# Two-layer transformer forward pass with mixed attention streams and feed-forward blocks

A Trainium2 kernel in raw Bass, and a series of changes to it. Each change is traced through the code, then its result is given.

The sync queue loads `x` and streams weight chunks into staging slots. ACT splits each chunk into a float32r high part and DVE subtracts to obtain the low part, counted by `hi_done` and `lo_done`. PE transposes the activations into turn banks of PSUM, ACT copies out their high parts, DVE subtracts out their low parts, and PE then accumulates high by high, high by low and low by high products in PSUM banks 0 to 3. Attention heads run as slots between weight chunks, using one bank each for queries and keys, logits, turned probabilities and outputs. Every engine follows its own program, and counted semaphores such as `turned`, `turn_hi`, `turn_lo`, `chunk_used` and `x_ready` order the engines against each other.

## The inputs

The reference program's inputs, by name, type and shape:

~~~text
x: float32 [1, 256, 1024]
ab_w_in: float32 [1, 1024, 1440]
ab_q_norm: float32 [1, 384]
ab_w_uq: float32 [1, 384, 768]
ab_kv_norm: float32 [1, 256]
ab_w_ukv: float32 [1, 256, 1024]
ab_sinks: float32 [1, 8]
ab_w_out: float32 [1, 1024, 1024]
cd_w_in: float32 [1, 1024, 3080]
cd_b_forget: float32 [1, 8]
cd_rel_bias: float32 [1, 320, 8]
cd_w_out: float32 [1, 1024, 1024]
ln1_g: float32 [2, 1024]
ln1_b: float32 [2, 1024]
ffn_w_gate: float32 [2, 1024, 2816]
ffn_w_up: float32 [2, 1024, 2816]
ffn_w_down: float32 [2, 2816, 1024]
ln2_g: float32 [2, 1024]
ln2_b: float32 [2, 1024]
mem_2: float32 [1, 256, 1024]
norm_g_2: float32 [1, 1024]
mem_norm_g_2: float32 [1, 1024]
final_norm_g_2: float32 [1024]
w_in_2: float32 [1, 1024, 9472]
w_mem_kv_2: float32 [1, 1024, 1024]
gmlp_ln_g_2: float32 [1, 768]
w_spatial_2: float32 [1, 6, 128, 128]
b_spatial_2: float32 [1, 6, 128]
w_branch_a_2: float32 [1, 768, 1024]
w_branch_b_2: float32 [1, 768, 1024]
w_branch_c_2: float32 [1, 512, 1024]
w_out_2: float32 [1, 1024, 1024]
~~~

## The kernel

This version passes the check below. Parts that the changes do not touch are left out, as marked.

~~~python
from collections import namedtuple
from contextlib import ExitStack
import numpy as np
import concourse.bass as bass
from concourse import mybir
F32 = mybir.dt.float32
F32R = mybir.dt.float32r
ACT = mybir.ActivationFunctionType
ALU = mybir.AluOpType
P = 128
TT = 2
S = TT * P
D = 1024
CH = 64
MASKED = -1e30
HALF_D = D // 2
MLA_H, MLA_NOPE, MLA_ROPE, MLA_V = 8, 64, 32, 64
MLA_D = MLA_NOPE + MLA_ROPE
Q_RANK, KV_RANK = 384, 256
SWA_H, SWA_KV, HD = 8, 2, 64
FOX_H = CK_H = 8
AB_W = Q_RANK + KV_RANK + MLA_ROPE + SWA_H * HD + 2 * SWA_KV * HD
CD_W = 3 * FOX_H * HD + FOX_H + 3 * CK_H * HD
FF = 2816
ALPHA = 4 ** 0.25
LN_EPS, RMS_EPS = 1e-5, 1e-6
REL, REL_PITCH = 320, 384
MOBA_H, XA_H, HD2 = 6, 4, 128
AW, BW, CW = MOBA_H * HD2, 6 * 128, XA_H * HD2
ROT2 = 16
NS = 4
SLOT = 1024
WS = 2 * NS
TAIL = 4
# ... lines 35 to 49 left out
GEMMS, CHUNKS = plan_gemms()
WIDE = [g.name for g in GEMMS.values() if g.n == D]
WIDTH = [g.kp * g.n for g in GEMMS.values() for _ in range(g.steps * g.kc // g.kp)]
# ... lines 53 to 60 left out
TURNS = plan_turns()
def turned_at(names, t, k):
    if isinstance(names, tuple):
        return turned_at(names[k // 4], t, k % 4)
    name = names
    kc, g0 = TURNS[name]
    return g0 + 1 + (k // 2 if name[0] == "h" else t * -(-kc // 4) + k // 4)
AFTER_NORM = ("up0", "cd_in", "up1", "in_a")
# ... lines 69 to 87 left out
W_SLOT, FREED_BY = plan_slots()
# ... lines 89 to 100 left out
STAGE, STAGE_USE, STAGE_LAST = plan_stages()
LEAD = NS
# ... lines 103 to 107 left out
STREAMS = {"l0": (0, 16), "l1": (16, 32), "moba": (32, 38), "xa": (38, 42)}
L1_SLOTS = {11: 0, 12: 1, 13: 2, 14: 3, 15: 4, 16: 5, 17: 6, 18: 7, 20: 8, 21: 9, 22: 10, 25: 11, 26: 12, 27: 13}
def paired(h):
    return h < 8 or 16 <= h < 32
# ... lines 112 to 118 left out
MEM_K, MEM_V, TAB = 0, 1024, 2048
# ... lines 120 to 122 left out
EXTRA = 5120
ARENA = 14144
def view(base, offset, dims):
    return bass.AP(tensor=base.tensor, offset=base.offset + offset, ap=[base.ap[0]] + [list(d) for d in dims])
def build_program(nc, d, out):
    with ExitStack() as ctx:
        def sb(name, shape, dt=F32):
            return ctx.enter_context(nc.sbuf_tensor(name, shape, dt))
        def sem(name):
            return ctx.enter_context(nc.semaphore(name))
# ... lines 133 to 144 left out
        fox_rows = nc.dram_tensor("fox_rows", [FOX_H, S], F32, kind="Internal").ap()
# ... lines 146 to 169 left out
        psum = ctx.enter_context(nc.psum_tensor("psum", [P, 8, 512], F32))
        TURN_BANKS = {"cq": (2, 3), "ckv": (2, 3), "o0a": (0, 1), "o1a": (0, 1)}
        QK_BANK, LOGIT_BANK, PT_BANK, O_BANK = 4, 5, 6, 7
        def turn_bank(name, g):
            return psum[:, TURN_BANKS.get(name, (4, 5))[g % 2], :]
        def turn_parts(name, tiles):
            kc, g0 = TURNS[name]
            per = -(-kc // 4)
            return [(g0 + t * per + q, t, 4 * q, min(4, kc - 4 * q)) for t in tiles for q in range(per)]
# ... lines 179 to 192 left out
        constants_set = sem("constants_set")
        mla_ready, moba_ready = sem("mla_ready"), sem("moba_ready")
        f_abs, f_ln, log_f_ready, cum_ready, cum_copied = (sem("f_abs"), sem("f_ln"), sem("log_f_ready"),
                                                           sem("cum_ready"), sem("cum_copied"))
        rel_ready, wsp_ready = sem("rel_ready"), sem("wsp_ready")
        fox_stored, fox_spread, fox_masked = sem("fox_stored"), sem("fox_spread"), sem("fox_masked")
        key_twice = sem("key_twice")
        vn_ready, mixed, gated_b = sem("vn_ready"), sem("mixed"), sem("gated_b")
        y_ready, stored, final_sum = sem("y_ready"), sem("stored"), sem("final_sum")
        loads = ["x0", "x0b", "x1", "ident", "mem_g", "mem", "gains", "rope", "swa", "masks", "heads", "ln0", "ln1", "ln2",
                 "ln3",
                 "rel", "cum", "norm_g", "gmlp_g", "final_g", "wsp", "bsp"]
        loaded = {n: sem(f"loaded_{n}") for n in loads}
        def cols(at, width):
            return arena[:, at:at + width]
        def region(at, width):
            return arena[:, at:at + TT * width].rearrange("p (t n) -> p t n", t=TT)
        mem_x, o0 = region(O0, D), region(O0, D)
        mem_k, mem_v = region(MEM_K, CW), region(MEM_V, CW)
# ... lines 212 to 226 left out
        SWA_AT = Q_RANK + KV_RANK + MLA_ROPE
        SWA_GROUP = (2 + SWA_H // SWA_KV) * HD
        FOX_AT = FOX_H
        CK_AT = FOX_AT + 3 * FOX_H * HD
# ... lines 231 to 271 left out
        def w_hi(c, at, n):
            s = W_SLOT[c]
            return base_hi[:, s, at:at + n] if s < NS else extra_hi[:, s - NS, at:at + n]
# ... lines 275 to 277 left out
        def stage_of(c, w):
            s = STAGE[c]
            return stage[:, s, 0:w] if s < NS else late_stage[s // 2 % 2][:, s % 2, 0:w]
        def read(name, steps):
            u = GEMMS[name].u0 + steps - 1
            return acc_free[u % 2], TT * (u // 2 + 1)
        block = ctx.enter_context(nc.Block())
        @block.sync
        def _(sp):
            def load_x(t, at, n, name):
                sp.dma_start(x[:, t, at:at + n], d["x"][t * P:(t + 1) * P, at:at + n]).then_inc(loaded[name], 16)
            sp.dma_start(ident[:, :], d["ident"]).then_inc(loaded["ident"], 16)
            load_x(0, 0, HALF_D, "x0")
            def load_chunk(g, n):
                c = g.c0 + n
                if STAGE_LAST[c] >= 0:
                    sp.wait_ge(lo_done, STAGE_LAST[c] + 1)
                sp.dma_start(stage_of(c, WIDTH[c]), d["w_" + g.name][n]).then_inc(staged[STAGE[c]], 16)
            for g in GEMMS.values():
                if g.name[:2] == "up":
                    users = GEMMS["ukv" if g.name == "up0" else "down0"]
                    sp.wait_ge(chunk_used, users.c0 + users.steps * users.kc // users.kp)
                if g.name == "up1":
                    sp.wait_ge(max_ready, 24)
                for n in range(g.steps * g.kc // g.kp):
                    load_chunk(g, n)
                    if g.c0 + n == 0:
                        load_x(0, HALF_D, HALF_D, "x0b")
                    if g.c0 + n == NS - 1:
                        load_x(1, 0, D, "x1")
            for t in range(TT):
                for j in range(2):
                    cut = slice(j * 512, (j + 1) * 512)
                    sp.wait_ge(rms_done, 9 + 2 * t + j)
                    sp.dma_start(out[t * P:(t + 1) * P, cut], a2_out(t)[:, cut]).then_inc(stored, 16)
            sp.wait_ge(stored, 16 * 2 * TT)
        @block.gpsimd
        def _(pool):
            def load(name, dst, src):
                pool.dma_start(dst, src).then_inc(loaded[name], 16)
            def row(src, n):
                return bass.AP(tensor=src.tensor, offset=src.offset, ap=[[0, P], [1, n]])
            pool.memset(no_mask[:, :], 0.0).then_inc(constants_set, 1)
            pool.wait_ge(hi_done, 2)
            load("mem_g", row_g[:, :], row(d["mem_norm_g"], D))
            load("mem", mem_x, d["mem"].rearrange("(t p) n -> p t n", t=TT))
            load("gains", gains, row(d["gains"], Q_RANK + KV_RANK))
            load("heads", head_par[:, :, :].rearrange("p a h -> p (a h)"), row(d["head_par"], 16))
            pool.wait_ge(hi_done, 2 * NS)
            load("swa", table, d["swa"])
            load("rope", rope[:, :, :, :], d["rope"])
            pool.wait_ge(hi_done, 3 * NS)
            load("masks", masks[:, :, :], d["masks"])
            load("ln0", ln_par[:, :, :].rearrange("p a n -> p (a n)"),
# ... lines 332 to 334 left out
            load("wsp", wsp[:, :, :], d["wsp"])
            pool.wait_ge(loaded["wsp"], 16)
            pool.affine_select(out=wsp[:, :, :], in_=wsp[:, :, :], compare_op=ALU.is_ge, fill=0.0, base=0,
                               pattern=[[0, 6], [1, P]], channel_multiplier=-1).then_inc(wsp_ready, 1)
            pool.wait_ge(head_done, STREAMS["l0"][1])
            rel = d["rel"]
            for h in range(0, CK_H, 2):
                if h:
                    pool.wait_ge(pool_step, h)
                for at, keys in ((0, P), (P, S)):
                    load("rel", probs_t[:, :, at:at + keys],
                         bass.AP(tensor=rel.tensor, offset=h * REL_PITCH, ap=[[1, P], [REL_PITCH, 2], [1, keys]]))
                pool.wait_ge(loaded["rel"], 16 * (h + 2))
                for at, keys in ((0, P), (P, S)):
                    pool.tensor_scalar(table[:, h:h + 2, at:at + keys],
# ... lines 350 to 369 left out
            for k in range(1, 4):
                pool.wait_ge(x_ready, 2 * TT * k)
                if k == 1:
                    load("cum", cum_tri, d["cum"])
# ... lines 374 to 382 left out
        def _(pe):
            def turn(name, src, ready, tiles=range(TT)):
                for part in turn_parts(name, tiles):
                    turn_part(part, name, src, ready)
            def turn_tile(name, src, t, ready, count):
                for q, part in enumerate(turn_parts(name, [t])):
                    turn_part(part, name, tile_of(src), [(ready, count + q)])
            def turn_part(part, name, src, ready):
                g, t, k0, w = part
                for s, v in ready:
                    pe.wait_ge(s, v)
                if g >= 2:
                    pe.wait_ge(turn_lo, g - 1)
                for k in range(w):
                    last = pe.transpose(turn_bank(name, g)[:, k * P:(k + 1) * P], src(k0 + k, t), ident[:, :])
                last.then_inc(turned, 1)
            def step(g, j, hi, lo, k0=0, turned_by=None, between=None, second=None, late_part=None):
                u, cps = g.u0 + j, g.kc // g.kp
                pair = u % 2
                passes = [(t,) for t in range(TT)] if second else [tuple(range(TT))]
                for tiles in passes:
                    if second:
                        second(tiles[0])
                    if u >= 2:
                        pe.wait_ge(acc_free[pair], 2 * (u // 2) - (tiles == (0,)))
                    for m in range(cps):
                        n = j * cps + m
                        c = g.c0 + n
                        if late_part and tiles[0] == 0 and m == 1:
                            late_part()
                        for kk in range(g.kp):
                            k = m * g.kp + kk
                            wh, wl = w_hi(c, kk * g.n, g.n), w_lo(c, kk * g.n, g.n)
                            for t in tiles:
                                turn_of = turned_by is not None and j == 0 and turned_at(turned_by, t, k)
                                acc = psum[:, 2 * pair + t, 0:g.n]
                                ah, al = hi[:, k0 + k, t * P:(t + 1) * P], lo[:, k0 + k, t * P:(t + 1) * P]
                                pe.wait_ge(hi_done, c + 1)
                                if turn_of:
                                    pe.wait_ge(turn_hi, turn_of)
                                pe.matmul(acc, ah, wh, start=(k == 0), stop=False)
                                pe.wait_ge(lo_done, c + 1)
                                pe.matmul(acc, ah, wl, start=False, stop=False)
                                if turn_of:
                                    pe.wait_ge(turn_lo, turn_of)
                                last = pe.matmul(acc, al, wh, start=False, stop=(k == g.kc - 1))
                        if tiles[-1] == 1:
                            last.then_inc(chunk_used, 1)
                            if between and n in between:
                                between[n]()
            def gemm(name, hi, lo, k0=0, turned_by=None, between=None, second=None, first=0, late_part=None):
                g = GEMMS[name]
                for j in range(first, g.steps):
                    step(g, j, hi, lo, k0, turned_by, between, second=second if j == 0 else None,
                         late_part=late_part if j == 0 else None)
            def wide(name, hi, lo, turned_by, k0=0, between=None, head=0, second=None, first_turn=None):
                g = GEMMS[name]
                apart = not head and g.kc > TAIL
                if second is None:
                    pe.wait_ge(acc_free[g.u0 % 2], 2 * (g.u0 // 2))
                if isinstance(turned_by, tuple):
                    pe.wait_ge(turn_lo, turned_at(turned_by, 1, 0))
                spans = [(0, head)] if head else []
                spans += [(k, k + 1) for k in range(head, g.kc - TAIL)]
# ... lines 447 to 502 left out
            def first_steps(name, turn_name, norm, between):
                g = GEMMS[name]
                cps = g.kc // g.kp
                def free(j, t):
                    u = g.u0 + j
                    pe.wait_ge(acc_free[u % 2], 2 * (u // 2) - 1 + t)
                def operands(j, t, k):
                    return (psum[:, 2 * ((g.u0 + j) % 2) + t, 0:g.n], g.c0 + j * cps + k // g.kp, k % g.kp * g.n,
                            xt_hi[:, k, t * P:(t + 1) * P], xt_lo[:, k, t * P:(t + 1) * P])
                def by_hi(j, t, chunks):
                    ks = range(chunks[0] * g.kp, (chunks[-1] + 1) * g.kp)
                    for k in ks:
                        acc, c, at, ah, al = operands(j, t, k)
                        pe.wait_ge(hi_done, c + 1)
                        pe.wait_ge(turn_hi, turned_at(turn_name, t, k))
                        pe.matmul(acc, ah, w_hi(c, at, g.n), start=(k == 0), stop=False)
                    for k in ks:
                        acc, c, at, ah, al = operands(j, t, k)
                        pe.wait_ge(turn_lo, turned_at(turn_name, t, k))
                        pe.matmul(acc, al, w_hi(c, at, g.n), start=False, stop=False)
                def by_lo(j, t, m):
# ... lines 524 to 529 left out
                        if between and j * cps + m in between:
                            between[j * cps + m]()
                first, last = turn_parts(turn_name, [0])
                turn_part(last, turn_name, tile_of(x), [(x_ready, 4 * norm + 2)])
                free(0, 0)
                by_hi(0, 0, (0, 1))
                by_hi(0, 0, (2, 3))
                free(1, 0)
                by_hi(1, 0, (0, 1, 2, 3))
                for m in range(cps):
                    by_lo(0, 0, m)
                first, last = turn_parts(turn_name, [1])
                turn_part(first, turn_name, tile_of(x), [(x_ready, 4 * norm + 3)])
                turn_part(last, turn_name, tile_of(x), [(x_ready, 4 * norm + 4)])
                free(0, 1)
                by_hi(0, 1, (0, 1))
                by_hi(0, 1, (2, 3))
                for m in range(cps):
                    by_lo(0, 1, m)
                free(1, 1)
                for m in range(cps):
                    by_lo(1, 0, m)
# ... lines 552 to 626 left out
                        nk = S if t else n0
                        acc = psum[:, LOGIT_BANK, t * n0:t * n0 + nk]
                        p0, b = (h % 2 * HD if paired(h) else 0), qk_buffer(h)
                        last = pe.matmul(acc, qk_t[p0:p0 + hd.dim, b, t * P:(t + 1) * P],
                                         qk_t[p0:p0 + hd.dim, b, S:S + nk], start=True, stop=True)
                    last.then_inc(logits_ready, 1)
            def slots(stream, *numbers):
                return lambda: [slot(stream, s) for s in numbers]
            tile_of = lambda m, at=0: (lambda k, t: m[:, t, at + k * P:at + (k + 1) * P])
            pe.wait_ge(constants_set, 3)
            for _ in range(3):
                pe.matmul(psum[:, O_BANK, 0:S], no_mask[:, 0:P], no_mask[:, :], start=True, stop=True)
            pe.wait_ge(loaded["ident"], 16)
            def heads_banks(name):
                pe.wait_ge(turn_lo, TURNS[name][1])
            def turn_queries():
                pe.wait_ge(*read("ab_in", 2))
                turn("cq", tile_of(proj0), [(rms_done, 4)])
            def keep_busy(n):
                for _ in range(n):
                    pe.matmul(psum[:, O_BANK, 0:S], no_mask[:, 0:P], no_mask[:, :], start=True, stop=True)
            def first_input(t):
                if t == 1:
                    turn("x0", tile_of(x), [(loaded["x1"], 16)], [1])
                    return
                turn_part(turn_parts("x0", [0])[0], "x0", tile_of(x), [(loaded["x0"], 16)])
                keep_busy(2)
            def second_input():
                turn_part(turn_parts("x0", [0])[1], "x0", tile_of(x), [(loaded["x0b"], 16)])
            gemm("ab_in", xt_hi, xt_lo, 0, "x0",
                 {7: lambda: turn("mem", tile_of(mem_x), [(rms_done, 1)], [0]),
                  8: lambda: turn("mem", tile_of(mem_x), [(rms_done, 2)], [1]),
                  9: turn_queries,
                  10: lambda: [heads_banks("cq"), slot("l0", 0), turn("ckv", tile_of(proj0, Q_RANK), [(rms_done, 6)])],
                  11: slots("l0", 1)},
                 second=first_input, late_part=second_input)
            pe.wait_ge(turn_lo, turned_at("ckv", 1, 1))
            gemm("uq", ht_hi, ht_lo, 8, "cq", {n: slots("l0", 2 + n) for n in range(3)})
            gemm("ukv", ht_hi, ht_lo, 11, "ckv", {n: slots("l0", 5 + n) for n in range(2)})
            gemm("mem_k", ht_hi, ht_lo, 0, None, {n: slots("l0", 7 + n) for n in range(4)})
            def first_results(name, src, heads, free):
                pe.wait_ge(*free)
                turn(name, tile_of(src), [(head_done, heads)])
            gemm("mem_v", ht_hi, ht_lo, 0, None,
                 {0: slots("l0", 11), 1: lambda: [slot("l0", 12), first_results("o0a", o0, 8, read("mem_k", 1))],
# ... lines 672 to 682 left out
            def cumulate():
                pe.wait_ge(log_f_ready, 1)
                pe.wait_ge(loaded["cum"], 16)
                for t in range(TT):
                    last = pe.matmul(psum[0:FOX_H, O_BANK, 0:S], log_f[:, 3, t, :], cum_tri[:, t, :],
# ... lines 688 to 706 left out
            def mix(groups):
                for g in groups:
# ... lines 709 to 713 left out
                    pe.matmul(psum[:, PT_BANK + g % 2, 0:S].rearrange("p (t n) -> p t n", t=TT), wsp[:, g, :],
                              b2[:, :, BW + g * P:BW + (g + 1) * P], start=True, stop=True).then_inc(mixed, 1)
            gemm("in_c", xt_hi, xt_lo, 0, None,
                 {0: lambda: turn("a", tile_of(a2), [(head_done, 38)], [0]),
# ... lines 718 to 736 left out
        def _(act):
# ... lines 738 to 748 left out
            def split_to(c):
                while done["chunks"] < min(c, CHUNKS):
                    split_hi(done["chunks"])
                    done["chunks"] += 1
            def gemm(name, evacuate=None, between=None, after=()):
                g = GEMMS[name]
                cps = g.kc // g.kp
                for j in range(g.steps):
                    for n in range(j * cps, (j + 1) * cps):
                        done["due"] = ahead(g.c0 + n)
                        if evacuate is not None and n == (j + 1) * cps - 1:
                            for s, v in after if j == 0 else ():
                                act.wait_ge(s, v)
                            pair = (g.u0 + j) % 2
                            act.wait_ge(chunk_used, g.c0 + n + 1)
                            for t in range(TT):
                                evacuate(j, t, psum[:, 2 * pair + t, :]).then_inc(acc_free[pair], 1)
                        if between and n in between:
                            between[n]()
                        split_to(done["due"])
            def turn(name, hi, k0=0, tiles=range(TT)):
                for part in turn_parts(name, tiles):
                    turn_part(part, name, hi, k0)
            def turn_part(part, name, hi=xt_hi, k0=0):
                g, t, k, w = part
                act.wait_ge(turned, g + 1)
                act.copy(hi[:, k0 + k:k0 + k + w, t * P:(t + 1) * P],
                         turn_bank(name, g)[:, 0:w * P].rearrange("p (k n) -> p k n", k=w)).then_inc(turn_hi, 1)
            def turn_scaled(part, name="x2"):
                g, t, k, w = part
                act.wait_ge(loaded["norm_g"], 16)
                act.wait_ge(turned, g + 1)
                for n in range(w):
                    last = act.activation(xt_hi[:, k + n, t * P:(t + 1) * P], turn_bank(name, g)[:, n * P:(n + 1) * P],
                                          ACT.Copy, scale=norm_g[:, k + n:k + n + 1])
                last.then_inc(turn_hi, 1)
            def turn_hidden(layer, j, dst):
                name = f"h{layer}"
                g = TURNS[name][1] + j
                act.wait_ge(turned, g + 1)
                act.copy(dst, turn_bank(name, g).rearrange("p (k n) -> p k n", k=2)).then_inc(turn_hi, 1)
            def wide(name, between=None, beyond=0):
                g = GEMMS[name]
                for k in range(g.kc):
                    done["due"] = min(ahead(g.c0 + k), g.c0 + g.kc + beyond)
                    if between and k in between:
                        between[k]()
                    split_to(done["due"])
            def slot(stream, s):
                lo_h, hi_h = STREAMS[stream]
                h = lo_h + s - 2
                if lo_h <= h < hi_h:
                    hd = head_of(h)
                    w = 4 * P if hd.full else 3 * P
                    act.wait_ge(p_turned, h + 1)
                    if h >= 2:
                        act.wait_ge(pv_ready, h - 1)
                    act.copy(probs_t[:, h % 2, 0:w], psum[:, PT_BANK, 0:w]).then_inc(p_copied, 1)
                split_to(done["due"])
                h = lo_h + s - 1
                if lo_h <= h < hi_h:
                    hd = head_of(h)
                    n0, b = keys0(hd), h % 4
                    act.wait_ge(max_ready, h + 1)
                    if hd.sink is not None:
                        act.activation(soft[:, b, 3, :], soft[:, b, 1, :], ACT.Exp,
                                       bias=head_par[:, 0, hd.sink:hd.sink + 1])
                    for t in range(TT):
                        p = probs[:, h % 2, t * n0:t * n0 + (S if t else n0)]
                        last = act.activation(p, p, ACT.Exp, bias=soft[:, b, 1, t:t + 1],
                                              accum_out=soft[:, b, 2, t:t + 1])
                    last.then_inc(exp_ready, 1)
            def slots(stream, *numbers):
                return lambda: [slot(stream, s) for s in numbers]
            def rms(k, src, junk, n, ready, tiles=range(TT)):
                for t in tiles:
                    for s, v in ready(t) if callable(ready) else ready:
                        act.wait_ge(s, v)
                    settle(act.activation(junk, src(t), ACT.Square, accum_out=rms_st[:, k, 0, t:t + 1]))
                    act.activation(rms_st[:, k, 1, t:t + 1], rms_st[:, k, 0, t:t + 1], ACT.Sqrt, scale=1.0 / n,
                                   bias=eps[:, 1:2]).then_inc(rms_sd, 1)
            def deviation(k, t, which_eps=0):
                act.wait_ge(ln_var, TT * k + t + 1)
                act.activation(ln_st[:, k, 28 + t:29 + t], ln_st[:, k, 25 + 2 * t:26 + 2 * t], ACT.Sqrt,
                               bias=eps[:, which_eps:which_eps + 1]).then_inc(ln_sd, 1)
            def norm_and_turn(k, name):
                act.preload_act_table(ACT.Sqrt)
                deviation(k, 0)
                turn(name, xt_hi, 0, [0])
                split_to(done["chunks"] + 2)
                deviation(k, 1)
                split_to(done["chunks"] + 2)
                turn(name, xt_hi, 0, [1])
            def copy_to(dst):
                return lambda j, t, acc: act.copy(*dst(j, t, acc))
            def up(layer):
                g = GEMMS[f"up{layer}"]
                cps = g.kc // g.kp
                act.preload_act_table(ACT.Silu)
                for j in range(g.steps):
                    for m in range(cps):
                        split_to(ahead(g.c0 + j * cps + m))
                        if m == 1 and j:
                            turn_hidden(layer, j - 1, ht_hi[:, 2 * j - 2:2 * j, :])
                    pair = (g.u0 + j) % 2
                    act.wait_ge(chunk_used, g.c0 + (j + 1) * cps)
                    for t in range(TT):
                        act.activation(u_tile[:, j % 2, t, :], psum[:, 2 * pair + t, 0:256], ACT.Silu
                                       ).then_inc(silu_ready, 1)
            def down(layer):
                wide(f"down{layer}", {1: lambda: turn_hidden(layer, 10, ht_hi[:, 20:22, :])}, TAIL)
            act.preload_act_table(ACT.Sqrt)
            first, last = turn_parts("x0", [0])
            turn_part(first, "x0")
            split_to(1)
            turn_part(last, "x0")
            split_to(NS)
            turn("x0", xt_hi, 0, [1])
            def memory_norm():
                act.wait_ge(constants_set, 3)
                rms(0, lambda t: mem_x[:, t, :], arena[:, Q0:Q0 + D], D, [(loaded["mem"], 16)])
            def low_rank_norms():
                rms(1, lambda t: proj0[:, t, 0:Q_RANK], arena[:, K0:K0 + Q_RANK], Q_RANK, [read("ab_in", 2)])
                rms(2, lambda t: proj0[:, t, Q_RANK:Q_RANK + KV_RANK], arena[:, K0:K0 + KV_RANK], KV_RANK, [])
            def first_slot():
                act.wait_ge(loaded["heads"], 16)
                slot("l0", 0)
            gemm("ab_in", copy_to(lambda j, t, acc: (proj0[:, t, j * 480:(j + 1) * 480], acc[:, 0:480])),
# ... lines 877 to 907 left out
            norm_and_turn(2, "f1")
            up(1)
            down(1)
            act.preload_act_table(ACT.Sqrt)
            deviation(3, 0)
            for part in turn_parts("x2", [0]):
                turn_scaled(part)
            h_junk = probs[:, :, :].rearrange("p b n -> p (b n)")
            rms(3, lambda t: x[:, t, :], h_junk, D, lambda t: [(x_ready, 14 + 2 * t)], [0])
            split_to(done["chunks"] + 2)
            deviation(3, 1)
            split_to(done["chunks"] + 2)
            for part in turn_parts("x2", [1]):
                turn_scaled(part)
            rms(3, lambda t: x[:, t, :], h_junk, D, lambda t: [(x_ready, 14 + 2 * t)], [1])
            root = lambda t: rms_st[:, 3, 2, t:t + 1]
            act.wait_ge(rms_done, 8)
            def pieces(dst, gate_from):
                def evacuate(j, t, acc, n=512):
                    at = j * 512
                    cut = min(max(gate_from - at, 0), n)
# ... lines 929 to 940 left out
            def gate(j, t, acc):
                return act.activation(sig[:, t, j * 512:(j + 1) * 512], acc, ACT.Sigmoid, scale=root(t))
            act.wait_ge(x_ready, 16)
            gemm("gate_a", gate, {s: slots("xa", s) for s in range(7)})
            gemm("branch_a", None, {0: lambda: turn("b", ht_hi, 6, [0]), 1: lambda: turn("b", ht_hi, 6, [1]),
# ... lines 946 to 957 left out
            for t in range(TT):
                for j, junk in enumerate((B2, B2 + 512)):
                    act.wait_ge(x_ready, 16 + 2 * t + j + 1)
                    act.activation(arena[:, junk:junk + 512], x[:, t, j * 512:(j + 1) * 512], ACT.Square,
                                   accum_out=rms_st[:, 4, j, t:t + 1]).then_inc(final_sum, 1)
# ... lines 963 to 966 left out
        def _(dve):
            done = {"chunks": 0, "steps": 0}
            def settle(ins):
                done["steps"] += 1
                ins.then_inc(dve_step, 1)
                dve.wait_ge(dve_step, done["steps"])
            def split_lo(c):
                w = WIDTH[c]
                dve.wait_ge(hi_done, c + 1)
                dve.tensor_tensor(w_lo(c, 0, w), stage_of(c, w), w_hi(c, 0, w).bitcast(F32), ALU.subtract
                                  ).then_inc(lo_done, 1)
            def split_to(c):
                while done["chunks"] < min(c, CHUNKS):
                    split_lo(done["chunks"])
                    done["chunks"] += 1
            def gemm(name, evacuate=None, between=None):
                g = GEMMS[name]
                cps = g.kc // g.kp
                for j in range(g.steps):
                    for n in range(j * cps, (j + 1) * cps):
                        if evacuate is not None and n == (j + 1) * cps - 1:
                            u = g.u0 + j
                            dve.wait_ge(chunk_used, g.c0 + n + 1)
                            for t in range(TT):
                                evacuate(j, t, psum[:, 2 * (u % 2) + t, 0:g.n], acc_free[u % 2],
                                         2 * (u // 2) + t + 1)
                        if between and n in between:
                            between[n]()
                        split_to(ahead(g.c0 + n))
            def turn(name, hi, lo, k0=0, tiles=range(TT)):
                for part in turn_parts(name, tiles):
                    turn_part(part, hi, lo, k0, name)
            def turn_part(part, hi, lo, k0, name):
                g, t, k, w = part
                dst = (slice(None), slice(k0 + k, k0 + k + w), slice(t * P, (t + 1) * P))
                dve.wait_ge(turn_hi, g + 1)
                if name == "x2":
                    for n in range(w):
                        dst = (slice(None), k + n, slice(t * P, (t + 1) * P))
                        last = dve.scalar_tensor_tensor(lo[dst], turn_bank(name, g)[:, n * P:(n + 1) * P],
                                                        norm_g[:, k + n:k + n + 1], hi[dst].bitcast(F32),
                                                        ALU.mult, ALU.subtract)
                    last.then_inc(turn_lo, 1)
                    return
                dve.tensor_tensor(lo[dst], turn_bank(name, g)[:, 0:w * P].rearrange("p (k n) -> p k n", k=w),
                                  hi[dst].bitcast(F32), ALU.subtract).then_inc(turn_lo, 1)
            def turn_hidden(layer, j, at):
                name = f"h{layer}"
                g = TURNS[name][1] + j
                dve.wait_ge(turn_hi, g + 1)
                dve.tensor_tensor(ht_lo[:, at, :], turn_bank(name, g).rearrange("p (k n) -> p k n", k=2),
                                  ht_hi[:, at, :].bitcast(F32), ALU.subtract).then_inc(turn_lo, 1)
            def wide(name, between=None, beyond=0):
                g = GEMMS[name]
                for k in range(g.kc):
                    if between and k in between:
                        between[k]()
                    split_to(min(ahead(g.c0 + k), g.c0 + g.kc + beyond))
# ... lines 1025 to 1033 left out
            def slot(stream, s):
                lo_h, hi_h = STREAMS[stream]
                h = lo_h + s
                if lo_h <= h < hi_h and not (paired(h) and h % 2):
                    dim = P if paired(h) else head_of(h).dim
                    dve.wait_ge(qk_turned, turns_of(h))
                    if last_user(h) >= 0:
                        dve.wait_ge(logits_ready, last_user(h) + 1)
                    dve.tensor_copy(qk_t[0:dim, qk_buffer(h), :], psum[0:dim, QK_BANK, :]).then_inc(qk_copied, 1)
                h = lo_h + s - 3
                if lo_h <= h < hi_h:
                    hd = head_of(h)
                    dve.wait_ge(pv_ready, h + 1)
                    dv = hd.v(0).shape[-1]
                    for t in range(TT):
                        o, r = psum[:, O_BANK, t * dv:(t + 1) * dv], soft[:, h % 4, 4, t:t + 1]
                        if hd.gate is None:
                            last = dve.tensor_scalar(hd.out(t), o, r, None, ALU.mult)
                        else:
                            last = dve.scalar_tensor_tensor(hd.out(t), o, r, hd.gate(t), ALU.mult, ALU.mult)
                    last.then_inc(head_done, 1)
                h = lo_h + s - 2
                if lo_h <= h < hi_h:
                    hd = head_of(h)
                    b = h % 4
                    dve.wait_ge(exp_ready, h + 1)
                    if hd.sink is not None:
                        settle(dve.tensor_tensor(soft[:, b, 2, :], soft[:, b, 2, :], soft[:, b, 3, :], ALU.add))
                    settle(dve.reciprocal(soft[:, b, 4, :], soft[:, b, 2, :]))
                h = lo_h + s - 1
                if lo_h <= h < hi_h:
                    hd = head_of(h)
                    n0, b = keys0(hd), h % 4
                    if h == 16 or h == 20:
                        dve.wait_ge(fox_masked, 2 if h == 16 else 4)
                    if h == 24:
                        dve.wait_ge(rel_ready, 2)
                    dve.wait_ge(logits_ready, h + 1)
                    if h >= 2:
                        dve.wait_ge(p_turned, h - 1)
                    for t in range(TT):
                        at, nk = t * n0, S if t else n0
                        added = no_mask[:, 0:nk] if hd.mask is None else hd.mask[:, at:at + nk]
                        last = dve.tensor_tensor_reduce(probs[:, h % 2, at:at + nk], psum[:, LOGIT_BANK, at:at + nk],
                                                        added, hd.scale, -3e38, ALU.add, ALU.max,
                                                        soft[:, b, 0, t:t + 1])
                    settle(last)
                    if hd.sink is None:
                        last = dve.tensor_scalar(soft[:, b, 1, :], soft[:, b, 0, :], -1.0, None, ALU.mult)
                    else:
                        last = dve.tensor_scalar(soft[:, b, 1, :], soft[:, b, 0, :],
                                                 head_par[:, 0, hd.sink:hd.sink + 1], -1.0, ALU.max, ALU.mult)
                    last.then_inc(max_ready, 1)
            def slots(stream, *numbers):
                return lambda: [slot(stream, s) for s in numbers]
            def rms(k, src, dst, gain, tiles=range(TT)):
                for t in tiles:
                    dve.wait_ge(rms_sd, TT * k + t + 1)
                    settle(dve.reciprocal(rms_st[:, k, 2, t:t + 1], rms_st[:, k, 1, t:t + 1]))
                    dve.scalar_tensor_tensor(dst(t), src(t), rms_st[:, k, 2, t:t + 1], gain, ALU.mult, ALU.mult
                                             ).then_inc(rms_done, 1)
            def statistics(k, t, n, part):
                return dve.bn_stats(ln_st[:, k, 12 * t + 6 * n:12 * t + 6 * n + 6], part)
            def variance(k, t):
                dve.bn_aggr(ln_st[:, k, 24 + 2 * t:26 + 2 * t], ln_st[:, k, 12 * t:12 * t + 12]).then_inc(ln_var, 1)
                dve.wait_ge(ln_var, TT * k + t + 1)
            def deviate(k, t, m, gain, first=True):
                r = ln_st[:, k, 30 + t:31 + t]
                if first:
# ... lines 1103 to 1114 left out
            def norm_tile(k, t):
                dve.wait_ge(loaded[f"ln{k}"], 16)
                r = ln_st[:, k, 30 + t:31 + t]
                for j in range(2):
# ... lines 1119 to 1124 left out
                    dve.scalar_tensor_tensor(part, part, r, ln_par[:, 1, j * 512:(j + 1) * 512],
                                             ALU.mult, ALU.add).then_inc(x_ready, 1)
            def norm_and_turn(k, projection, name):
                g = GEMMS[projection]
# ... lines 1129 to 1141 left out
            def rotate(a, b, cos, sin, tmp):
# ... lines 1143 to 1147 left out
                settle(dve.tensor_tensor(b, tmp(2), tmp(3), ALU.add))
            def angles(n, heads):
                return view(rope[:, n, :, :], 0, [[16, TT], [0, heads], [1, 16]])
            def up(layer):
# ... lines 1152 to 1154 left out
                for j in range(g.steps):
# ... lines 1156 to 1159 left out
                    pair = (g.u0 + j) % 2
                    for t in range(TT):
                        dve.wait_ge(silu_ready, silus + 2 * j + t + 1)
                        dve.tensor_tensor(h_tile[:, j % 2, t, :], u_tile[:, j % 2, t, :],
                                          psum[:, 2 * pair + t, 256:512], ALU.mult).then_inc(acc_free[pair], 1)
            def down(layer):
                wide(f"down{layer}", {1: lambda: turn_hidden(layer, 10, slice(20, 22))}, TAIL)
            dve.memset(eps[:, 0:1], LN_EPS).then_inc(constants_set, 1)
            dve.memset(eps[:, 1:2], RMS_EPS).then_inc(constants_set, 1)
            first, last = turn_parts("x0", [0])
            turn_part(first, xt_hi, xt_lo, 0, "x0")
            split_to(1)
            turn_part(last, xt_hi, xt_lo, 0, "x0")
            split_to(NS)
            turn("x0", xt_hi, xt_lo, 0, [1])
            def memory_norm():
                dve.wait_ge(loaded["mem_g"], 16)
                rms(0, lambda t: mem_x[:, t, :], lambda t: mem_x[:, t, :], row_g[:, :])
            def copy_key(g):
                dve.wait_ge(*read("ab_in", 2 + g))
                at = SWA_AT + g * SWA_GROUP
                dve.tensor_copy(twice_k[:, :, g, :].rearrange("p t (a n) -> p t a n", a=2),
                                view(proj0[:, 0, at:at + HD], 0, [[AB_W, TT], [0, 2], [1, HD]])
                                ).then_inc(key_twice, 1)
            def first_slot():
                dve.wait_ge(loaded["swa"], 16)
                dve.wait_ge(loaded["heads"], 16)
                slot("l0", 0)
            def low_rank_norms():
                dve.wait_ge(loaded["gains"], 16)
                rms(1, lambda t: proj0[:, t, 0:Q_RANK], lambda t: proj0[:, t, 0:Q_RANK], gains[:, 0:Q_RANK])
                rms(2, lambda t: proj0[:, t, Q_RANK:Q_RANK + KV_RANK], lambda t: proj0[:, t, Q_RANK:Q_RANK + KV_RANK],
                    gains[:, Q_RANK:])
            def mla_keys():
                dve.wait_ge(loaded["rope"], 16)
                tmp = lambda n: arena[:, K0 + 512 + n * 64:K0 + 512 + n * 64 + TT * 16].rearrange(
                    "p (t h n) -> p t h n", t=TT, h=1)
# ... lines 1197 to 1215 left out
            gemm("ukv", None, {0: mla_queries, 1: slots("l0", 6)})
            dve.wait_ge(loaded["masks"], 16)
            gemm("mem_k", None, {n: slots("l0", 7 + n) for n in range(4)})
            gemm("mem_v", None, {0: slots("l0", 11), 1: lambda: [slot("l0", 12), turn("o0a", xt_hi, xt_lo)],
# ... lines 1220 to 1237 left out
            def copy_cumulated():
                dve.wait_ge(cum_ready, 1)
                dve.tensor_copy(cum_k[0:FOX_H, :], psum[0:FOX_H, O_BANK, 0:S]).then_inc(cum_copied, 1)
            gemm("cd_in", None, {4: forget_abs, 5: forget_log, 7: copy_cumulated,
                                 **{n: slots("l1", s) for n, s in L1_SLOTS.items()},
# ... lines 1243 to 1366 left out
def kernel(**inputs):
# ... lines 1368 to 1405 left out
    d = {n: nc.dram_tensor(f"in_{n}", m.shape, mybir.dt.from_np(m.dtype), kind="ExternalInput").ap()
         for n, m in arrays.items()}
    out = nc.dram_tensor("out_x", (S, D), F32, kind="ExternalOutput").ap()
# ... lines 1409 to 1412 left out
~~~

## The check

Each version is built for the chip and then run in the instruction-level simulator with its race detector on. The run must end, and the outputs must be finite and agree with the reference within bounds. A version can fail by a data race (a PSUM bank conflict among them), a semaphore race, a deadlock, NaN or inf, wrong values, a read of memory that it has not written, or a refusal by the build. The simulator fills memory that was never written with NaN and refuses most reads of bytes that still belong to an earlier tile.

## Change 1, to the kernel above

~~~diff
--- before.py
+++ after.py
@@ -536,10 +536,11 @@
                 by_hi(0, 0, (2, 3))
                 free(1, 0)
                 by_hi(1, 0, (0, 1, 2, 3))
+                first, last = turn_parts(turn_name, [1])
                 for m in range(cps):
                     by_lo(0, 0, m)
-                first, last = turn_parts(turn_name, [1])
-                turn_part(first, turn_name, tile_of(x), [(x_ready, 4 * norm + 3)])
+                    if m == 1:
+                        turn_part(first, turn_name, tile_of(x), [(x_ready, 4 * norm + 3)])
                 turn_part(last, turn_name, tile_of(x), [(x_ready, 4 * norm + 4)])
                 free(0, 1)
                 by_hi(0, 1, (0, 1))
~~~

In `first_steps`, the first group of tile 1 transposes moves from after the loop of `by_lo(0, 0, m)` calls into that loop, following `m == 1`. Two things are to be checked: whether the `x_ready` and `turn_lo` waits in `turn_part` can be met without the later `by_lo` matmuls, and whether the turn bank being overwritten has been read by both ACT and DVE.

DVE raises `x_ready` in `norm_tile` once per 512 columns, so `4 * norm + 3` marks the first half of tile 1. That half needs `deviation(k, 1)`, which on ACT follows tile 0's turns and two splits. PE issued tile 0's transposes earlier, and `by_hi(1, 0, (0, 1, 2, 3))` has already waited for `hi_done` through both steps' chunks. `by_lo(0, 0, 2)` and `by_lo(0, 0, 3)` extend unfinished sums of tile 0 whose weights tile 1 still needs, so they free nothing for this chain. With g = g0 + 2 the `turn_lo` wait is for g0 + 1, which the second loop of `by_hi(0, 0, ...)` already awaited.

Outside the names in `TURN_BANKS`, groups alternate between banks 4 and 5, so group g0 + 2 overwrites group g0. DVE subtracts group g0 after `turn_hi` shows ACT's copy done, then raises `turn_lo` to g0 + 1, so both reads have ended. The open sums lie in banks 0 to 3; the Trainium skill's page "PSUM — Partial Sum Buffer" confines a start's clearing to its own bank.

Verdict: it passes the check.

Result: the version passed the check.

## Change 2, to the kernel above

~~~diff
--- before.py
+++ after.py
@@ -659,7 +659,7 @@
                   9: turn_queries,
                   10: lambda: [heads_banks("cq"), slot("l0", 0), turn("ckv", tile_of(proj0, Q_RANK), [(rms_done, 6)])],
                   11: slots("l0", 1)},
-                 second=first_input, late_part=second_input)
+                 second=lambda t: turn("x0", tile_of(x), [(loaded[f"x{t}"], 16)], [t]))
             pe.wait_ge(turn_lo, turned_at("ckv", 1, 1))
             gemm("uq", ht_hi, ht_lo, 8, "cq", {n: slots("l0", 2 + n) for n in range(3)})
             gemm("ukv", ht_hi, ht_lo, 11, "ckv", {n: slots("l0", 5 + n) for n in range(2)})
~~~

The `ab_in` call on PE drops `late_part` and transposes all of each `x0` tile in `second`, waiting on `loaded["x0"]` or `loaded["x1"]` at 16. Two things are to be checked: whether the wait before tile 0 covers the DMA that fills `x[:, 0, HALF_D:]`, and whether the ACT and DVE order of `turn_part` and `split_to(1)` can proceed with PE's new order.

Tile 0 of `x` arrives by two DMAs. `load_x(0, 0, HALF_D, "x0")` fills columns 0 to 511 and raises `loaded["x0"]` to 16. `load_x(0, HALF_D, HALF_D, "x0b")`, issued after chunk 0, fills columns 512 to 1023 and raises `loaded["x0b"]`. The new `turn` runs both parts of tile 0 under `loaded["x0"]` at 16. Its second part has k0 = 4, so `tile_of(x)` reads columns 512 to 1023 while PE has waited for nothing on `loaded["x0b"]`. The Trainium skill's page "DMA: Bandwidth & Descriptors" gives the completion semaphore as the only ordering of a DMA's data. The transposes can read the second half while it is being written: a data race in `x`.

The order of ACT and DVE itself holds. PE puts the two groups into banks 4 and 5 before the first `ab_in` matmul. ACT turns the first, splits chunk 0 and turns the second, and DVE follows through `turn_hi` and `hi_done`. PE's matmuls then find `hi_done` and `lo_done` at 1, so no circle forms. The first place alone breaks.

Verdict: it fails with a data race.

Result: the version failed with a data race.

~~~text
RaceCondition: Single-core race (core 0)
READ(x) without proper synchronization with prior op WRITE(x) that updates loaded_x0b to 16, but this READ only waited on loaded_x0b >= 0. The prior op is SDMA packets on HWDGE queue of SP (qSPDynamicHW) engines 0,1,2,3,4,5,6,7,8,9,10,11,12,13,14,15 (#3 on engine 0).
Prior Instruction I-60 :  SP DMACopy out=[dt.float32@x_set+512:[[2048, 128], [1, 512]]] in=[dt.float32@in_x_set+512:[[1024, 128], [1, 512]]] queue=qSPDynamicHW mode=Copy oob_is_err=True cce_op=AluOpType.bypass single_packet=False ant_dge_precooked=True  update:S[loaded_x0b]+=16
[cut]
~~~

## Change 3, to the kernel above

~~~diff
--- before.py
+++ after.py
@@ -284,10 +284,10 @@
         block = ctx.enter_context(nc.Block())
         @block.sync
         def _(sp):
-            def load_x(t, at, n, name):
-                sp.dma_start(x[:, t, at:at + n], d["x"][t * P:(t + 1) * P, at:at + n]).then_inc(loaded[name], 16)
+            def load_x(t, at, n):
+                sp.dma_start(x[:, t, at:at + n], d["x"][t * P:(t + 1) * P, at:at + n]).then_inc(loaded[f"x{t}"], 16)
             sp.dma_start(ident[:, :], d["ident"]).then_inc(loaded["ident"], 16)
-            load_x(0, 0, HALF_D, "x0")
+            load_x(0, 0, HALF_D)
             def load_chunk(g, n):
                 c = g.c0 + n
                 if STAGE_LAST[c] >= 0:
@@ -302,9 +302,9 @@
                 for n in range(g.steps * g.kc // g.kp):
                     load_chunk(g, n)
                     if g.c0 + n == 0:
-                        load_x(0, HALF_D, HALF_D, "x0b")
+                        load_x(0, HALF_D, HALF_D)
                     if g.c0 + n == NS - 1:
-                        load_x(1, 0, D, "x1")
+                        load_x(1, 0, D)
             for t in range(TT):
                 for j in range(2):
                     cut = slice(j * 512, (j + 1) * 512)
@@ -652,7 +652,7 @@
                 turn_part(turn_parts("x0", [0])[0], "x0", tile_of(x), [(loaded["x0"], 16)])
                 keep_busy(2)
             def second_input():
-                turn_part(turn_parts("x0", [0])[1], "x0", tile_of(x), [(loaded["x0b"], 16)])
+                turn_part(turn_parts("x0", [0])[1], "x0", tile_of(x), [(loaded["x0"], 32)])
             gemm("ab_in", xt_hi, xt_lo, 0, "x0",
                  {7: lambda: turn("mem", tile_of(mem_x), [(rms_done, 1)], [0]),
                   8: lambda: turn("mem", tile_of(mem_x), [(rms_done, 2)], [1]),
~~~

Both half-loads of tile 0 of `x` now increment `loaded["x0"]`, and `second_input` waits for 32 there instead of 16 on `loaded["x0b"]`. Two things are to be checked: whether `loaded["x0"]` at 16 proves that `x[:, 0, 0:HALF_D]` has landed, and whether `loaded["x0"]` reaches 32 only once `x[:, 0, HALF_D:]` has landed too.

`load_x(0, 0, HALF_D)` and `load_x(0, HALF_D, HALF_D)` now both add 16 to `loaded["x0"]`. SP issues the second after chunk 0 with no wait on the first, so both can be in flight together. Each covers 128 partitions and so spreads over 16 DMA engines, every one of which adds 1 when its own share has landed. The Trainium skill's page "DMA: Bandwidth & Descriptors" warns that two DMAs in flight on one semaphore can fill each other's counts. Ten increments from the first half and six from the second make 16 while six engines' shares of the first half are still missing. The wait `[(loaded["x0"], 16)]` in `first_input` can therefore pass before `x[:, 0, 0:HALF_D]` is complete, and PE's first group of transposes may read unwritten rows. This is a semaphore race at the first place.

At the second place the two DMAs supply 16 + 16 = 32, and tile 1 counts on `loaded["x1"]`. The value 32 needs every increment of both halves, so the wait in `second_input` does cover the whole tile. It cannot protect the earlier read.

Verdict: it fails with a semaphore race.

Result: the version failed with a semaphore race.

~~~text
SemaphoreRace: PE (I-747) waits for semaphore $155 loaded_x0 >= 16, which can be met by SP (I-58) (incremented it to 16) and also by SP (I-60) (incremented it to 32): on hardware the wait may pass after either.
~~~

## Change 4, to the kernel above

~~~diff
--- before.py
+++ after.py
@@ -914,9 +914,8 @@
                 turn_scaled(part)
             h_junk = probs[:, :, :].rearrange("p b n -> p (b n)")
             rms(3, lambda t: x[:, t, :], h_junk, D, lambda t: [(x_ready, 14 + 2 * t)], [0])
-            split_to(done["chunks"] + 2)
+            split_to(done["chunks"] + NS)
             deviation(3, 1)
-            split_to(done["chunks"] + 2)
             for part in turn_parts("x2", [1]):
                 turn_scaled(part)
             rms(3, lambda t: x[:, t, :], h_junk, D, lambda t: [(x_ready, 14 + 2 * t)], [1])
@@ -1166,10 +1165,7 @@
                 wide(f"down{layer}", {1: lambda: turn_hidden(layer, 10, slice(20, 22))}, TAIL)
             dve.memset(eps[:, 0:1], LN_EPS).then_inc(constants_set, 1)
             dve.memset(eps[:, 1:2], RMS_EPS).then_inc(constants_set, 1)
-            first, last = turn_parts("x0", [0])
-            turn_part(first, xt_hi, xt_lo, 0, "x0")
-            split_to(1)
-            turn_part(last, xt_hi, xt_lo, 0, "x0")
+            turn("x0", xt_hi, xt_lo, 0, [0])
             split_to(NS)
             turn("x0", xt_hi, xt_lo, 0, [1])
             def memory_norm():
~~~

ACT groups `NS` chunk splits before `deviation(3, 1)`, and DVE now finishes both parts of the tile 0 `x0` turn before its first `split_lo`. Two things are to be checked: whether ACT's grouped splits can finish without DVE work that waits for `deviation(3, 1)`, and whether the second part's `turn_hi` can arrive before DVE has raised `lo_done` for the first chunk.

The grouped `split_to(done["chunks"] + NS)` stands after `up(1)` and `down(1)` in ACT's program. ACT's program opens with the `x0` turns, so that line matters only if those turns complete.

At the opening, PE still runs `first_input`, which turns only the first group of tile 0, and calls `late_part` at `m == 1`. Between them lie the `m == 0` matmuls, the second of which sits behind `pe.wait_ge(lo_done, c + 1)` with c = 0. `lo_done` reaches 1 only through DVE's `split_lo(0)`. DVE now places that inside `split_to(NS)`, behind `turn("x0", xt_hi, xt_lo, 0, [0])`, whose second part waits for the second `turn_hi`. ACT has turned the first group and run `split_to(1)`, and raises that `turn_hi` only after the second `turned`. PE raises the second `turned` in `second_input`, behind its `lo_done` wait.

PE waits for DVE with `lo_done` at 0, DVE waits for ACT with one `turn_hi` of two, and ACT waits for PE with one `turned` of two. The circle is closed, and the grouped splits are never reached.

Verdict: it deadlocks.

Result: the version deadlocked.

~~~text
DeadlockException: Deadlock detected!
simulate(): machine quiescent with 25 timeline(s) still parked — deadlock:
  core 0 I-10219: parked on SemWait { wait: SyncWait { sync_type: semaphore, id: 115, ant_name: Some("turn_hi"), wait_mode: sem_ge_imm, wait_value: Some(2), wait_reg: None }, receive_overhead_ns: 7 }
  core 0 I-10221: parked on DeviceAcquire { device: Engine { engine: DVE, component: WAIT_STAGE }, role: OTHER, parts: DeviceParts { mask: 65535, mode: 0 } }
  core 0 I-10223: parked on DeviceAcquire { device: Engine { engine: DVE, component: WAIT_STAGE }, role: OTHER, parts: DeviceParts { mask: 65535, mode: 0 } }
  core 0 I-10225: parked on DeviceAcquire { device: Engine { engine: DVE, component: WAIT_STAGE }, role: OTHER, parts: DeviceParts { mask: 65535, mode: 0 } }
[cut]
~~~
